# A change to a kernel

A Trainium2 kernel in Tile. Each change is traced through the code before it is run; then its result is given, and at the end why.

## The inputs

From the reference program:

~~~python
D_MODEL = 1024
BATCH = 1
SEQ = 512
DEPTH = 2
N_EVEN = (DEPTH + 1) // 2
N_ODD = DEPTH // 2
EPS = 1e-6
NEG_INF = -1e30
Q_BLOCK = 128
FOX_WIDTH = D_MODEL // 2
FOX_HEAD_DIM = 64
FOX_HEADS = FOX_WIDTH // FOX_HEAD_DIM
SC_WIDTH = D_MODEL - FOX_WIDTH
SC_GROUPS = SC_WIDTH // 64
SC_K = 3
AB_IN = 3 * FOX_WIDTH + FOX_HEADS + 3 * SC_WIDTH
LRU_WIDTH = D_MODEL
LRU_BW = 256
LRU_BLOCKS = LRU_WIDTH // LRU_BW
RG_CONV_K = 4
RG_C = 8.0
RG_MIN_RAD = 0.9
RG_MAX_RAD = 0.999
MEM_LEN = 256
MEM_HEADS = 4
MEM_HEAD_DIM = D_MODEL // MEM_HEADS
D_FF = ((8 * D_MODEL // 3 + 255) // 256) * 256
D_MIX = D_MODEL
POOL_WIDTH = D_MIX // 4
POOL_WINDOWS = (2, 4, 8, 16)
POOL_GROUP_DIM = POOL_WIDTH // len(POOL_WINDOWS)
NSA_WIDTH = D_MIX - POOL_WIDTH
N_Q_HEADS = 8
HEAD_DIM = NSA_WIDTH // N_Q_HEADS
N_KV_GROUPS = 2
HEADS_PER_GROUP = N_Q_HEADS // N_KV_GROUPS
KV_WIDTH = N_KV_GROUPS * HEAD_DIM
N_BRANCHES = 3
CMP_STRIDE = 16
CMP_BLOCK = 2 * CMP_STRIDE
SLC_BLOCK = 64
WINDOW = 512
def setup_inputs(seed=0):
    out = dict(first_inputs(seed))
    for name, value in second_inputs(seed + 1).items():
        if name != "x":
            out[name + "_2"] = value
    return out
def setup_inputs(seed=0):
    import zlib
    import numpy as np
    out = dict(_drawn_inputs(seed))
    spreads = {}
    factors = {'g_mix_post': 2.668,
     'g_cross_pre': 3.039,
     'g_cross_post': 2.722,
     'g_ffn_pre': 2.776,
     'g_ffn_post': 3.911,
     'c_conv_b': 3.164,
     'c_b_a': 39.359,
     'c_b_i': 8.0,
     'pool_scale_2': 22.623,
     'cmp_pos_k_2': 90.331,
     'cmp_k_w1_2': 2.841,
     'cmp_k_w2_2': 2.874,
     'cmp_pos_v_2': 33.072,
     'ln1_b_2': 3.445,
     'b_gate_2': 2.855}
    for name, (base, spread) in spreads.items():
        noise = np.random.default_rng([zlib.crc32(name.encode()), seed]).standard_normal(out[name].shape)
        drawn = base * np.exp(spread * noise) if base else spread * noise
        out[name] = jnp.asarray(drawn.astype(out[name].dtype))
    for name, factor in factors.items():
        out[name] = (out[name] * factor).astype(out[name].dtype)
    return out
~~~

## The kernel

This version passes the check below. Parts that the changes do not touch are left out, as marked.

~~~python
from contextlib import ExitStack
import numpy as np
import concourse.bass as bass
import concourse.tile as tile
from concourse import mybir
from concourse._compat import with_exitstack
F32 = mybir.dt.float32
F32R = mybir.dt.float32r
AF = mybir.ActivationFunctionType
OP = mybir.AluOpType
AX = mybir.AxisListType
P = 128
T = 512
NT = T // P
D = 1024
ND = D // P
# ... lines 17 to 22 left out
DFF = 2816
# ... lines 24 to 38 left out
ROWS = [((k * P, P, 0),) for k in range(ND)]
# ... lines 40 to 60 left out
        ent.append(((n,), ND, lambda i, n=n: _cols(i[n][0])))
# ... lines 62 to 69 left out
            ent.append(((n, l), HD2, lambda i, n=n, l=l: _rows(i[n][l])))
    q = np.arange(P)
    ent.append((("ident",), P, lambda i: np.eye(P, dtype=np.float32)))
    ent.append((("causal",), P, lambda i: np.where(q[:, None] >= q[None, :], 0.0, NEG).astype(np.float32)))
    ent.append((("hm8",), 8, lambda i: (q[:, None] % 32 == np.arange(8)[None, :]).astype(np.float32)))
    ent.append((("hm4",), 4, lambda i: np.where(q[:, None] // 32 == np.arange(4)[None, :], 0.5, 0.0).astype(np.float32)))
    win = np.where(q < 64, [[2], [8]], [[4], [16]]).astype(np.float32)
    ent.append((("invw",), 2, lambda i: (1.0 / win).T.astype(np.float32)))
    ent.append((("rc16",), 32, lambda i: (1.0 / np.minimum(np.arange(1, 17)[None, None, :], win.T[:, :, None])).reshape(P, 32).astype(np.float32)))
    t = np.arange(4)[None, :, None] * P + q[:, None, None]
    n = np.arange(32)[None, None, :]
    ok = ((16 * n + 31 <= t) & (n < 31)).reshape(P, P)
    ent.append((("cadd",), P, lambda i: np.where(ok, 0.0, NEG).astype(np.float32)))
    ent.append((("cmul",), P, lambda i: ok.astype(np.float32)))
    at, o = {}, 0
    for key, n, _ in ent:
        at[key] = (o, n)
        o += n
    return ent, at, o
def _kt(name, idx, rows, c0, cn):
    return tuple((name, idx, r, rn, c0, cn, 0, P * j) for j, (r, rn) in enumerate(rows))
def _full(k0, n, base=0, step=P):
    return [(base + (k0 + j) * step, step) for j in range(n)]
def _pieces(base, tile):
    return tuple((base + HD2 * s + f, n, r) for s, f, n, t, r in PACK if t == tile)
def _width(key):
    w = max(b[7] + b[5] for b in key)
    return w + (-w) % P if w < UNIT else w
def _pack(order, inp):
    out = np.zeros((len(order), P, UNIT), np.float32)
    for u, key in enumerate(order):
        for name, idx, r, rn, c, cn, to_r, to_c in key:
            out[u, to_r:to_r + rn, to_c:to_c + cn] = inp[name][idx][r:r + rn, c:c + cn]
    return out
class _Weights:
    def __init__(self, nc, pool, src, order, record):
        self.nc, self.pool, self.src, self.order, self.record = nc, pool, src, order, record
        self.loaded, self.split, self.used = 0, 0, 0
        self.stage, self.parts, self.high, self.held = {}, {}, [], set()
        self.behind = lambda: None
    def _ahead(self, loads, splits):
        nc, pool = self.nc, self.pool
        n = len(self.order)
        splits = min(splits, n, min(self.held, default=self.used) + WBUFS)
        loads = min(loads, n)
        while self.split < splits or (self.loaded < loads and self.loaded - self.split <= LOADS):
            if self.loaded < loads and self.loaded - self.split <= LOADS:
                i = self.loaded
                w = _width(self.order[i])
                s = pool.tile([P, UNIT], F32, tag="ws", bufs=LOADS + 1, name=f"ws{i}")
                nc.sync.dma_start(s[:, :w], self.src[i, :, :w])
                self.stage[i] = s
                self.loaded += 1
                continue
            i = self.split
            w = _width(self.order[i])
            s = self.stage.pop(i)
            h = pool.tile([P, UNIT], F32R, tag="wh", bufs=WBUFS, name=f"wh{i}")
            l = pool.tile([P, UNIT], F32R, tag="wl", bufs=WBUFS, name=f"wl{i}")
            nc.scalar.activation(h[:, :w], s[:, :w], AF.Copy)
            self.high.append((i, l[:, :w], s[:, :w], h[:, :w]))
            self.parts[i] = (h, l)
            self.split += 1
    def _low(self, upto):
        while self.high and self.high[0][0] <= upto:
            _, l, s, h = self.high.pop(0)
            self.nc.vector.tensor_tensor(l, s, h.bitcast(F32), op=OP.subtract)
    def boost(self, n=1):
        if not self.record:
            self._low(self.split - 1)
            self._ahead(self.split + n + LOADS, self.split + n)
    def start(self):
        if not self.record:
            self._ahead(LOADS + 1, 0)
    def take(self, key, hold=False, ahead=AHEAD):
        i = self.used
        if hold:
            self.held.add(i)
        if self.record:
            self.order.append(key)
            self._ahead(i + 1, i + 1)
        else:
            assert self.order[i] == key, (i, key, self.order[i])
            self._low(i + ahead - 1)
            self._ahead(i + 1 + ahead + LOADS, i + 1 + ahead)
        self._low(i)
        self.used += 1
        self.behind()
        h, l = self.parts.pop(i)
        return (h, l, i) if hold else (h, l)
    def release(self, units):
        self.held -= {u[2] for u in units}
def _run_all(gen):
    try:
        while True:
            next(gen)
    except StopIteration as e:
        return e.value
def _weave(main, fill, rate):
    due = 0.0
    for _ in main:
        due += rate
        while due >= 1.0:
            due -= 1.0
            next(fill, None)
    for _ in fill:
        pass
class _Stages:
    def __init__(self):
        self.live = []
    def tick(self):
        self.live = [g for g in self.live if next(g, self) is not self]
    def add(self, gen):
        if next(gen, self) is not self:
            self.live.append(gen)
    def flush(self):
        while self.live:
            self.tick()
class _Group:
    def __init__(self, core, keysets, rhs, rows, parts):
        self.c, self.rhs, self.rows, self.parts, self.n = core, rhs, rows, parts, len(keysets)
        self.keys = list(zip(*keysets))
        self.at = [(i, j) for i, keys in enumerate(self.keys) for j in range(_width(keys[0]) // P)]
        self.units, self.pss = {}, None
    def step(self, part, k):
        c = self.c
        self.pss = self.pss or [c.ps() for _ in range(self.n)]
        i, j = self.at[k]
        several = len(self.parts) > 1
        if part == 0 and j == 0:
            self.units[i] = [c.W.take(key, True, 0 if several else AHEAD) for key in self.keys[i]]
        (t0, t1), r = self.parts[part], self.rows[k]
        b = [x[:, t0:t1] for x in self.rhs(k)]
        w = slice(P * j, P * j + P)
        for ps, u in zip(self.pss, self.units[i]):
            c.mm3(ps[:, t0:t1], (u[0][:r, w], u[1][:r, w]), b, k == 0, k == len(self.rows) - 1)
        if part == len(self.parts) - 1 and self.at[k + 1:k + 2] != [(i, j + 1)]:
            c.W.release(self.units.pop(i))
class _Products:
    def __init__(self, core, keys, rhs, rows, grouped):
        self.c, self.keys, self.rhs, self.rows, self.grouped = core, keys, rhs, rows, grouped
        self.done = 0
    def step(self):
        if self.done == 0:
            self.group = _Group(self.c, [self.keys(m) for m in range(self.grouped)], self.rhs, self.rows, ((0, T),))
        self.group.step(0, self.done)
        self.done += 1
    def early(self, chunks, there):
        c, behind = self.c, [None, None]
        for k in chunks + [None, None]:
            while k is not None and not there(k):
                yield "out"
            yield "out"
            last, ready = behind
            if last is not None:
                c.lo(c.hl[:, last], c.y[:, last], c.hh[:, last])
            if k is not None:
                c.hi(c.hh[:, k], c.y[:, k])
            if ready is not None:
                yield "unit"
                self.step()
            behind = [k, last]
    def full(self):
        if self.grouped:
            while self.done < len(self.rows):
                self.step()
            yield from enumerate(self.group.pss)
        for m in range(self.grouped, ND - TAIL):
            yield m, _run_all(self.c.lin(self.keys(m), self.rhs, self.rows))
    def tail(self):
        c, tiles, K = self.c, {}, len(self.rows)
        for half, (t0, t1) in enumerate(HALVES):
            for m in range(ND - TAIL, ND):
                if half == 0:
                    tiles[m] = c.ps(), [c.W.take(key, True) for key in self.keys(m)]
                ps, units = tiles[m]
                at = [(u, slice(P * j, P * j + P)) for u, key in zip(units, self.keys(m)) for j in range(_width(key) // P)]
                for k in range(K):
                    (wh, wl, _), w = at[k]
                    r = self.rows[k]
                    c.mm3(ps[:, t0:t1], (wh[:r, w], wl[:r, w]), [x[:, t0:t1] for x in self.rhs(k)], k == 0, k == K - 1)
                if half == 1:
                    c.W.release(units)
                yield half, m, ps
class _Squares:
    def __init__(self, core):
        self.c, self.parts = core, None
    def add(self, m, src, t0, t1):
        c, act = self.c, self.c.nc.scalar.activation
        if self.parts is None:
            self.parts = [c.t("acc", 2), c.t("sq", 2)]
        if m in (0, ND - 1):
            act(self.parts[m > 0][:, t0:t1], src, AF.Square)
            return
        acc, sq = self.parts[0][:, t0:t1], c.t()[:, t0:t1]
        act(sq, src, AF.Square)
        c.nc.gpsimd.tensor_tensor(acc, acc, sq, op=OP.add)
class _Rms:
# ... lines 268 to 287 left out
    def steps(self):
        c, nc, g = self.c, self.c.nc, self.g
        rest = None
        for half, (t0, t1) in enumerate(HALVES):
            for k in range(ND):
                x, t, hh = c.x[:, k, t0:t1], c.t()[:, t0:t1], c.hh[:, k, t0:t1]
# ... lines 294 to 296 left out
                c.hi(hh, x, 1.0 if g is None else g[:, k:k + 1])
# ... lines 298 to 303 left out
    def _low(self, k, t0, t1):
        c, nc, g = self.c, self.c.nc, self.g
        x, hh, hl = c.x[:, k, t0:t1], c.hh[:, k, t0:t1], c.hl[:, k, t0:t1]
        if g is None:
            c.lo(hl, x, hh)
            nc.gpsimd.tensor_scalar(x, x, ALPHA, 1.0, op0=OP.mult, op1=OP.mult)
        else:
            nc.vector.scalar_tensor_tensor(hl, x, g[:, k:k + 1], hh.bitcast(F32), op0=OP.mult, op1=OP.subtract)
            self.x2.add(k, x, t0, t1)
class _LayerNorm:
# ... lines 314 to 316 left out
    def tile(self, m, ps, t0, t1):
        c, nc = self.c, self.c.nc
        x, src = c.x[:, m, t0:t1], ps[:, t0:t1]
        if self.scale is None:
# ... lines 321 to 325 left out
        if m == 1:
# ... lines 327 to 329 left out
            for k in range(ND):
                on = nc.vector if k < 2 else nc.gpsimd
                on.tensor_tensor(c.x[:, k], c.x[:, k], shift, op=OP.subtract)
# ... lines 333 to 344 left out
    def factors(self, half):
# ... lines 346 to 350 left out
        nc.vector.tensor_tensor(v, e, v, op=OP.subtract)
# ... lines 352 to 356 left out
    def steps(self):
        c, nc = self.c, self.c.nc
        rest = None
        for half, (t0, t1) in enumerate(HALVES):
            R, C = self.RC[half][:, :HALF], self.RC[half][:, HALF:]
            for k in range(ND):
# ... lines 363 to 366 left out
                nc.vector.tensor_tensor(t, t, C, op=OP.subtract)
                nc.gpsimd.tensor_scalar(f, t, g, b, op0=OP.mult, op1=OP.add)
                if self.out is not None:
                    nc.sync.dma_start(self.out[k * P:(k + 1) * P, t0:t1], f)
                else:
                    nc.scalar.activation(c.hh[:, k, t0:t1], t, AF.Identity, scale=g, bias=b)
# ... lines 373 to 379 left out
    def _low(self, k, f, t0, t1):
        c = self.c
        c.lo(c.hl[:, k, t0:t1], f, c.hh[:, k, t0:t1])
        c.nc.gpsimd.tensor_scalar(c.x[:, k, t0:t1], f, ALPHA, 1.0, op0=OP.mult, op1=OP.mult)
class _Core:
    def __init__(self, ctx, tc, w, pv, ramp, xT, memT, out, order, record):
# ... lines 386 to 390 left out
        main = ctx.enter_context(tc.tile_pool(name="main", bufs=1))
# ... lines 392 to 396 left out
        self.hh = main.tile([P, ND, T], F32R, name="hh")
        self.hl = main.tile([P, ND, T], F32R, name="hl")
# ... lines 399 to 403 left out
        self.W = _Weights(nc, wpool, w, order, record)
        self.bg = _Stages()
        self.W.behind = self.bg.tick
# ... lines 407 to 410 left out
        self.W.start()
# ... lines 412 to 431 left out
    def lo(self, out, src, hi):
        self.nc.vector.tensor_tensor(out, src, hi.bitcast(F32), op=OP.subtract)
    def hi(self, out, src, scale=1.0):
        self.nc.scalar.activation(out, src, AF.Copy, scale=scale)
    def split(self, h, l, src):
        self.hi(h, src)
        self.lo(l, src, h)
    def cut(self, k):
        self.W.boost()
        self.split(self.hh[:, k], self.hl[:, k], self.y[:, k])
# ... lines 442 to 447 left out
    def h(self, k, rows=P, c0=0, c1=T):
        return self.hh[:rows, k, c0:c1], self.hl[:rows, k, c0:c1]
    def lin(self, keys, rhs, rows, M=P, N=T, tag="ps"):
        ps = None
        k, K = 0, len(rows)
        for key in keys:
            yield "unit"
            ps = ps or self.ps(tag)
            wh, wl = self.W.take(key)
# ... lines 457 to 493 left out
    def factor(self, sums, products):
        next(products)
        next(products)
        r = self.rstd(sums)
        d = self.diag(r, NT)
        ps = _run_all(products)
# ... lines 500 to 504 left out
    def prenorm(self, g):
        sums = _Squares(self)
        for c in range(ND):
            x = self.x[:, c]
            self.hi(self.hh[:, c], x, g[:, c:c + 1])
            self.nc.vector.scalar_tensor_tensor(self.hl[:, c], x, g[:, c:c + 1], self.hh[:, c].bitcast(F32),
                                                op0=OP.mult, op1=OP.subtract)
            sums.add(c, x, 0, T)
        return sums.parts
    def join(self, products, post, first, hooks={}):
        for m, ps in products.full():
# ... lines 516 to 518 left out
        tail = products.tail()
# ... lines 520 to 525 left out
        def advance(n):
            nonlocal done
            while done < n:
                next(steps)
                self.W.boost()
                done += 1
        for j, (_, m, ps) in enumerate(tail):
            advance(J["pre"][j])
            post.tile(m, ps, HALF, T)
            self.W.boost(J['boost'])
# ... lines 536 to 541 left out
        if first is None:
# ... lines 543 to 557 left out
    def out(self, name, idx, rows, order, rhs=None, grouped=GROUPED):
        keys = lambda m: [tuple((name, idx, r, n, m * P, P, to, P * j) for j, k in enumerate(order[k0:k0 + 4])
                                for r, n, to in rows[k]) for k0 in (0, 4)]
        return _Products(self, keys, rhs or (lambda k: self.h(order[k])), [P] * ND, grouped)
    def ffn_keys(self, l, gate, up, j):
        return [self.lin_keys(name, l, c0 + j * P) for name, c0 in (gate, up)]
    def ffn(self, l, gate, up, down, first, sums, done, post, nxt):
        nc = self.nc
        def hidden(pg, pu, hh, hl, R):
            th, a, b = self.t(), self.t(), self.t()
            g = pg
            if R is not None:
# ... lines 570 to 575 left out
            yield
            if R is not None:
                nc.vector.tensor_tensor(b, b, R, op=OP.mult)
            self.hi(hh, b)
            yield
            self.lo(hl, b, hh)
        R = None
        with self.tc.tile_pool(name="ffn", bufs=1) as pool:
            for p, (j0, n) in enumerate(PARTS):
                hh = pool.tile([P, 8, T], F32R, tag="hidh", name=f"hidh{p}")
                hl = pool.tile([P, 8, T], F32R, tag="hidl", name=f"hidl{p}")
                rows = [P] * ND
                tiles = [keys for j in range(n) for keys in self.ffn_keys(l, gate, up, j0 + j)]
                if sums is not None and p == 0:
                    ps, _, R = self.factor(sums, self.lin(tiles[4], self.h, rows))
                    first, R = first + [ps], self.keep(R)
                for j in range(n):
                    pg, pu = (first.pop(0) if first else _run_all(self.lin(tiles[2 * j + i], self.h, rows)) for i in range(2))
                    self.bg.add(hidden(pg, pu, hh[:, j], hl[:, j], R))
                self.bg.flush()
                keys = lambda m: [_kt(down, l, _full(j0 + k0, min(4, n - k0)), m * P, P) for k0 in range(0, n, 4)]
                rhs = lambda k: (hh[:, k], hl[:, k])
                if p < len(PARTS) - 1:
                    for m in range(ND):
                        done(m, p, _run_all(self.lin(keys(m), rhs, [P] * n)))
            return self.join(_Products(self, keys, rhs, [P] * n, 0), post, nxt)
    def ffn1(self, l, first, state, post, nxt):
        nc = self.nc
        def done(m, p, ps):
            y = self.y[:, m]
            if p == 0:
                nc.scalar.activation(y, ps, AF.Copy, scale=0.5)
            else:
                nc.vector.scalar_tensor_tensor(y, ps, 0.5, y, op0=OP.mult, op1=OP.add)
        return self.ffn(l, ("w_ffn_gu", 0), ("w_ffn_gu", DFF), "w_ffn_down", first, state, done, post, nxt)
    def ffn2(self, l, n, first, post, nxt):
        def done(m, p, ps):
            x = self.x[:, m]
            self.nc.vector.scalar_tensor_tensor(x, ps, 0.25, x, op0=OP.mult, op1=OP.add)
# ... lines 615 to 621 stand in the diff
        self.kind = next(gen, None)
    def step(self):
        self.kind = next(self.gen, None)
    def units(self):
        while self.due >= 1.0 and self.kind == "unit":
            self.due -= 1.0
            self.step()
    def finish(self):
        while self.kind:
            self.step()
def _pipe(jobs, ready=lambda n: None, fills=()):
    live, n = [], 0
    jobs = list(jobs)
    while n < len(jobs) or live:
        work = []
        for fill, due in fills:
            fill.due += due(n)
            if fill.kind == "out":
                work.append((OUT, fill.step))
            work.append((FILL, fill.units))
        if n < len(jobs):
            ready(n)
            live.append(jobs[n])
        for job in list(live):
            now = next(job, None)
            if now is None:
                live.remove(job)
            else:
                work += now
        for _, f in sorted(work, key=lambda w: w[0]):
            f()
        n += 1
class _Attention:
    def __init__(self, core, pool, stride, chunks, probs=5):
        self.c, self.pool, self.stride, self.chunks, self.probs = core, pool, stride, chunks, probs
    def tile(self, scores, i, n, turned, gate=None, last=None, aside=lambda: None):
        c, nc = self.c, self.c.nc
        m, z, r = c.s(1), c.s(1), c.s(1)
        box = {}
        def start():
            box["s"] = scores()
        def largest():
            nc.vector.tensor_reduce(m, box["s"][:, :n], axis=AX.X, op=OP.max, negate=True)
            aside()
        def exp():
            p = box["p"] = self.pool.tile([P, n], F32, tag=f"p{n}" if self.chunks == 2 else "p",
                                              bufs=self.probs, name="p")
            nc.scalar.activation(p, box["s"][:, :n], AF.Exp, bias=m, accum_out=z)
        def factor():
            p = box["p"]
            nc.vector.reciprocal(r, z)
            if gate is not None:
                nc.vector.tensor_tensor(r, r, gate, op=OP.mult)
            nc.gpsimd.tensor_scalar(p, p, r, 1.0, op0=OP.mult, op1=OP.mult)
        def turn():
            ps = box["t"] = c.ps()
            for k in range(n // P):
                nc.tensor.transpose(ps[:, k * P:(k + 1) * P], box["p"][:, k * P:(k + 1) * P], c.ident)
        def high():
            if not turned:
                w = self.stride * (self.chunks - 1) + T
                turned[:] = [self.pool.tile([P, w], F32R, tag=f"pt{x}", name=f"pt{x}") for x in "hl"]
            box["src"] = box["t"][:, :n].rearrange("p (k q) -> p k q", q=P)
            box["view"] = []
            for pt in turned:
                base = pt[:, i * P:i * P + P]
                box["view"].append(bass.AP(tensor=base.tensor, offset=base.offset,
                                           ap=[base.ap[0], [self.stride, n // P], [1, P]]))
            nc.scalar.activation(box["view"][0], box["src"], AF.Copy)
        yield [(SCORES, start)]
        yield [(MAX, largest), (EXP, exp)]
        yield [(FACTOR, factor)]
        for _ in range(self.probs - 4):
            yield []
        yield [(TURN, turn)]
        yield [(HIGH, high), (LOW, lambda: c.lo(box["view"][1], box["src"], box["view"][0]))]
        if last is not None:
            values, take = last
            yield [(VALUES, values)]
            yield [(AFTER, take)]
    def keys(self, turned, k, q0):
        o = self.stride * k
        return [pt[:, o + q0:o + T] for pt in turned]
def log1p_exp(c, out, e, s2):
    nc = c.nc
    nc.vector.tensor_scalar(out, e, 2.0, None, op0=OP.add)
    nc.vector.reciprocal(out, out)
    nc.vector.tensor_tensor(out, out, e, op=OP.mult)
    nc.vector.tensor_tensor(s2, out, out, op=OP.mult)
    nc.vector.tensor_scalar(e, s2, 2.0 / 17, None, op0=OP.mult)
    yield
    for n in (15, 13, 11, 9, 7, 5, 3):
        nc.vector.scalar_tensor_tensor(e, e, 2.0 / n, s2, op0=OP.add, op1=OP.mult)
    yield
    nc.vector.scalar_tensor_tensor(out, e, 2.0, out, op0=OP.add, op1=OP.mult)
def fox(c, state):
    nc = c.nc
    name = "ab_w_in"
    with c.tc.tile_pool(name="fox", bufs=1) as pool:
        vh = pool.tile([P, NT, FOXW], F32R, name="vh")
        vl = pool.tile([P, NT, FOXW], F32R, name="vl")
        kz = [[[pool.tile([P, T], F32R, name=f"kz{i}{a}{x}") for x in "hl"] for a in "ab"] for i in range(2)]
# ... lines 724 to 733 left out
        fh, fl = c.W.take(tuple((name, 0, k * P, P, f0, 8, 0, 8 * k) for k in range(ND)))
        for k in range(ND):
            wh, wl = c.W.take(((name, 0, k * P, P, 2 * FOXW, FOXW, 0, 0),))
# ... lines 737 to 740 left out
        def forget():
# ... lines 742 to 760 left out
            nc.vector.tensor_tensor(z, z, a, op=OP.subtract)
# ... lines 762 to 772 left out
            nc.vector.tensor_tensor(nmov[32:64], stat[32:64].bitcast(F32), ps[32:64], op=OP.subtract)
            nc.gpsimd.memset(nmov[64:], 1.0)
            nc.vector.tensor_tensor(stat[96:], ps[96:], stat[96:].bitcast(F32), op=OP.subtract)
# ... lines 776 to 781 left out
        for t in range(NT):
            c.hi(vh[:, t], pv[t], r[:, t:t + 1])
            nc.vector.scalar_tensor_tensor(vl[:, t], pv[t], r[:, t:t + 1], vh[:, t].bitcast(F32),
                                           op0=OP.mult, op1=OP.subtract)
        q = {}
        state_ = {"pairs": 0}
        def project(p, ps=None):
            if ps is None:
# ... lines 790 to 793 left out
            q[p] = [pool.tile([P, T], F32R, tag=f"q{x}", bufs=2, name=f"q{x}") for x in "hl"]
            c.split(q[p][0], q[p][1], t)
# ... lines 796 to 799 left out
            for a in range(2):
                h, l = kz[p % 2][a]
                half = slice(64 * a, 64 * a + 64)
                c.split(h[half], l[half], t[half])
# ... lines 804 to 827 left out
        def filling():
# ... lines 829 to 831 left out
            yield from products.early(order[:-1], taken.__contains__)
        order, taken = [4, 5, 6, 7, 0, 1, 2, 3], {4, 5, 6, 7}
        products = c.out("ab_w_out", 0, ROWS, order)
# ... lines 835 to 876 left out
        c.cut(3)
        fill.finish()
    return products
class _Memory:
    def __init__(self, c, l, pool):
# ... lines 882 to 884 left out
        self.h = [pool.tile([P, ND, MEM], F32R, name=f"mem{x}") for x in "hl"]
        src = c.memT.rearrange("(c p) t -> p c t", p=P)
        acc = pool.tile([P, MEM], F32, name="macc")
        for k in range(ND):
# ... lines 889 to 892 left out
            nc.vector.scalar_tensor_tensor(self.h[1][:, k], m, g[:, k:k + 1], self.h[0][:, k].bitcast(F32),
                                           op0=OP.mult, op1=OP.subtract)
# ... lines 895 to 912 left out
    def project(self, h):
# ... lines 914 to 916 left out
        for m in range(2):
            k = 0
            for key in c.lin_keys("w_xkv", self.l, h * 256 + m * P):
                yield "unit"
                wh, wl = c.W.take(key)
# ... lines 922 to 927 left out
        for k0 in range(0, ND, 2):
            yield "unit"
            pv = pv or [c.ps(), c.ps()]
            wh, wl = c.W.take(tuple(("w_xkv", self.l, (k0 + j) * P, P, D + h * 256, 256, 0, 256 * j) for j in range(2)))
# ... lines 932 to 938 left out
    def take_k(self, h):
        c, nc = self.c, self.c.nc
        pk, ts = self.raw[h][0], []
        self.k[h] = [self.pool.tile([P, 2, MEM], F32R, tag=f"k{x}", bufs=2, name=f"k{x}") for x in "hl"]
# ... lines 943 to 948 left out
        for m in range(2):
            c.lo(self.k[h][1][:, m], ts[m], self.k[h][0][:, m])
    def take_v(self, h):
        c, nc = self.c, self.c.nc
        pv = self.raw.pop(h)[1]
        self.v[h] = [self.pool.tile([P, 2, MEM], F32R, tag=f"v{x}", bufs=2, name=f"v{x}") for x in "hl"]
# ... lines 955 to 958 left out
        for t in range(2):
            nc.vector.scalar_tensor_tensor(vl[:, t], pv[t][:, :MEM], self.rk[:, t:t + 1], vh[:, t].bitcast(F32),
                                           op0=OP.mult, op1=OP.subtract)
def cross(c, l, mem, first, state, pool):
# ... lines 963 to 966 left out
    def keep_q(h, m, ps, low):
        if m == 0:
            q[h] = [pool.tile([P, 2, T], F32R, tag=f"q{x}", bufs=2, name=f"q{x}") for x in "hl"]
# ... lines 970 to 974 left out
        low.tensor_tensor(ql, t, qh.bitcast(F32), op=OP.subtract)
    def between(products):
        yield
        next(products)
        yield
        next(products)
        next(products)
# ... lines 982 to 993 left out
    products = c.out("w_xo", l, ROWS, list(range(ND)))
    done = {"h": 1}
    def filling():
# ... lines 997 to 1009 left out
        yield from products.early([0, 1, 2, 3, 4, 5], taken.__contains__)
# ... lines 1011 to 1042 left out
    fill.due = 2.0
    _pipe(jobs, ready, [(fill, lambda n: 2.0 if n < 5 else 2.4 if n < 15 else 0.6 if n < 24 else 0)])
    for k in range(6, ND):
        c.cut(k)
    fill.finish()
    return products
def rglru(c, first, state):
    nc = c.nc
    rows = [P] * ND
    with c.tc.tile_pool(name="lru", bufs=1) as pool:
# ... lines 1053 to 1073 left out
        def convolve(m, ps):
            b, j = divmod(m, 2)
            if j == 0:
                us[b] = [pool.tile([P, 2, T], F32R, tag=f"u{x}", bufs=2, name=f"u{x}") for x in "hl"]
# ... lines 1078 to 1089 left out
            on = nc.gpsimd if m < 6 else nc.vector
            on.tensor_tensor(us[b][1][:, j], v, us[b][0][:, j].bitcast(F32), op=OP.subtract)
        def gates(b):
            th = {}
            for n in ("c_w_a", "c_w_i"):
                key = tuple((n, (0, b), k * P, P, m * P, P, 0, (2 * m + k) * P) for m in range(2) for k in range(2))
                wh, wl = c.W.take(key)
# ... lines 1097 to 1101 left out
            def chain():
                for m in range(2):
                    o = 2 * b + m
                    for n, bias, to in (("c_w_a", ba, tt), ("c_w_i", bi, g)):
                        x = to[o] = pool.tile([P, T], F32, tag="tt" if to is tt else "g", bufs=5, name="gate")
# ... lines 1107 to 1115 left out
                for o in (2 * b, 2 * b + 1):
                    nc.vector.tensor_scalar(tt[o], tt[o], -1e-30, -1.0 / 16, op0=OP.min, op1=OP.mult)
                    nc.vector.scalar_tensor_tensor(g[o], a[o], 1.0, g[o], op0=OP.add, op1=OP.mult)
                if b == 0:
                    return
                yield
                batch = range(4) if b == 1 else range(2 * b, 2 * b + 2)
                for o in batch:
                    nc.scalar.activation(tt[o], tt[o], AF.Sqrt)
                for o in batch:
                    yield
                    nc.vector.tensor_tensor(g[o], g[o], tt[o], op=OP.mult)
                    nc.vector.tensor_tensor_scan(tt[o], a[o], g[o], 0.0, op0=OP.mult, op1=OP.add)
                    if b == 1:
                        nc.gpsimd.tensor_tensor(c.y[:, o], c.y[:, o], tt[o], op=OP.mult)
            c.bg.add(chain())
        def gate(m, ps, later=0):
            v = c.y[:, m]
            nc.vector.tensor_tensor(v, ps, R, op=OP.mult)
            for _ in range(later + 1):
                yield
            s = c.t()
            nc.scalar.activation(s, v, AF.Square, scale=GELU_C ** 0.5)
            yield
            nc.vector.scalar_tensor_tensor(s, s, 1.0, v, op0=OP.add, op1=OP.mult)
            yield
            nc.scalar.activation(s, s, AF.Tanh, scale=GELU_S)
            yield
            nc.vector.scalar_tensor_tensor(v, s, 1.0, v, op0=OP.add, op1=OP.mult)
        c.bg.add(factors())
        ps, _, R = c.factor(state, c.lin(c.lin_keys("c_w_in", 0, D), c.h, rows))
        R = c.keep(R)
        for m in range(4):
            c.bg.add(gate(m, first[m], 3 * m))
        for m in range(ND):
            c.bg.add(convolve(m, ps if m == 0 else project(D, m)))
            if m in (3, 5, 7):
                gates(m // 2 - 1)
# ... lines 1154 to 1160 stand in the diff
                for k in range(2):
                    c.split(pre[0][0][:, k], pre[0][1][:, k], c.y[:, k])
# ... lines 1163 to 1169 stand in the diff
        part(2)
        products.step()
        part(3)
        last(4)
        products.step()
        pre.clear()
        c.bg.tick()
        last(5)
        c.bg.tick()
        products.step()
        c.bg.tick()
        last(6)
        c.bg.flush()
        products.step()
        last(7)
        products.step()
        part(0)
        part(1)
    return products
def nsa(c, l, first, post, nxt):
    nc = c.nc
    name = "w_in_2"
    rows = [P] * ND
    H = slice(0, HD2)
    scale = HD2 ** -0.5
    with c.tc.tile_pool(name="nsa", bufs=1) as pool:
        pair = lambda shape, n: [pool.tile(shape, F32R, name=f"{n}{x}") for x in "hl"]
        ks, kw = pair([P, 2, 32 + T], "ks"), pair([P, 2, T], "kw")
        v = pair([P, NT, 384], "v")
        vc = [pair([P, NT, HD2], f"vc{g}") for g in range(2)]
        gates = pool.tile([P, NT, 24], F32, name="gates")
        hg = [pool.tile([P, 2, 32], F32, name=f"hg{j}") for j in range(2)]
        for x in hg:
            nc.gpsimd.memset(x, 0.0)
        products = c.out("w_out_2", l, [_pieces(256 + 4 * HD2 * g, t) for g in range(2) for t in range(3)]
                         + [((0, P, 0),), ((P, P, 0),)], [6, 7, 0, 1, 2, 3, 4, 5])
        q = {}
        def keep(t, ps=None):
            if ps is None:
                ps = yield from c.lin(c.packed(name, l, SW, t), c.h, rows)
            to = [([x[f:f + n, s % 2, 32:] for x in ks] if s < 2 else [x[f:f + n, s % 2] for x in kw], ps[r:r + n])
                  for s, f, n, u, r in PACK if u == t]
            def take():
                yield
                for (h, lw), src in to:
                    c.hi(h, src)
                yield
                for (h, lw), src in to:
                    c.lo(lw, src, h)
            c.bg.add(take())
        def queries(j):
            g, t = divmod(j, 3)
            cols = [256 + HD2 * (4 * g + s) for s in range(4)]
            ps = yield from c.lin(c.packed(name, l, cols, t), c.h, rows, tag="Y")
            yield "out"
            to = []
            for s, f, n, u, r in PACK:
                if u == t:
                    h = 4 * g + s
                    if h not in q:
                        q[h] = [pool.tile([P, T], F32R, tag=f"q{x}", bufs=3, name=f"q{x}") for x in "hl"]
# ... lines 1231 to 1236 stand in the diff
            raw, ab, done = c.y, ({}, {}), []
            for s, f, n, t, r in PACK:
                nc.scalar.activation(raw[f:f + n, s], first[t][r:r + n], AF.Copy)
            def block(j, ab, pos, half):
                t = c.t()[H, :496].rearrange("p (l n) -> p l n", n=31)
                s = raw[H, j].rearrange("p (n l) -> p l n", l=16)[:, :, half:half + 31]
                ps = pos[H, 16 * half:16 * half + 16, None].to_broadcast([HD2, 16, 31])
                nc.vector.tensor_tensor(t, s, ps, op=OP.add)
                yield
                g = j % 2
                h, lw = (x[H, :, 31 * g:31 * g + 31] for x in ab[half])
                c.hi(h, t)
                yield
                c.lo(lw, t, h)
            def blocks(kv, half):
                pos = c.pv(("cmp_pos_k_2", "cmp_pos_v_2")[kv], l)
                ab[kv][half] = [cmp.tile([P, 16, 62], F32R, tag=f"b{half}{x}", name=f"b{half}{x}") for x in "hl"]
                for g in range(2):
                    c.bg.add(block(2 * kv + g, ab[kv], pos, half))
            def compress(kv, n, then):
                ps = c.ps()
                for l0 in range(0, 32, 4):
                    yield "unit"
                    wh, wl = c.W.take(_kt(n, l, _full(l0, 4, 0, HD2), 0, HD2))
                    for i in range(l0, l0 + 4):
                        w = slice(P * (i - l0), P * (i - l0) + HD2)
                        c.mm3(ps[:62, :HD2], [x[H, i % 16] for x in ab[kv][i // 16]], (wh[H, w], wl[H, w]), i == 0, i == 31)
                    if l0 % 16 == 12 and kv == 0:
                        blocks(1, l0 // 16)
                c.bg.add(gelu(ps[:62, :HD2], hg[kv], then))
            def gelu(x, to, then):
                s, th, y = (c.t()[:62, :HD2] for _ in range(3))
                yield
                nc.scalar.activation(s, x, AF.Square, scale=GELU_C ** 0.5)
                yield
                nc.vector.scalar_tensor_tensor(s, s, 1.0, x, op0=OP.add, op1=OP.mult)
                yield
                nc.scalar.activation(th, s, AF.Tanh, scale=GELU_S)
# ... lines 1275 to 1285 left out
            def keys_out(hg):
# ... lines 1287 to 1293 left out
                nc.vector.scalar_tensor_tensor(ks[1][H, :, :32], src, 0.5, ks[0][H, :, :32].bitcast(F32),
                                               op0=OP.mult, op1=OP.subtract)
                done.append(True)
            def values_out(hg):
# ... lines 1298 to 1303 left out
                for low in range(2):
                    for g in range(2):
                        for b in range(4):
                            w = c.pv("hm4")[:, b:b + 1]
                            s = ps[:, HD2 * g:HD2 * g + HD2]
                            if low:
                                nc.vector.scalar_tensor_tensor(vc[g][1][:, b], s, w, vc[g][0][:, b].bitcast(F32),
                                                               op0=OP.mult, op1=OP.subtract)
# ... lines 1312 to 1314 left out
            def values(t, ps):
# ... lines 1316 to 1319 left out
                c.lo(v[1][:, t], ps[:, :384], v[0][:, t])
# ... lines 1321 to 1323 left out
            def pool_sums(m, ps):
# ... lines 1325 to 1331 left out
                for w, part in ((1, 0), (2, 64)) if m == 0 else ((1, 0), (2, 0), (4, 0), (8, 64)):
                    yield
                    src, dst = z[cur], z[1 - cur]
                    r = slice(part, P)
                    nc.vector.tensor_tensor(dst[r, 16:], src[r, 16:], src[r, 16 - w:16 + T - w], op=OP.add)
                    if part:
                        nc.vector.tensor_copy(dst[:part, 16:], src[:part, 16:])
# ... lines 1339 to 1342 left out
                nc.vector.scalar_tensor_tensor(d, win, c.pv("invw")[:, m:m + 1], u, op0=OP.mult, op1=OP.subtract)
                nc.vector.tensor_tensor(d[:, :16], win[:, :16], c.pv("rc16")[:, 16 * m:16 * m + 16], op=OP.mult)
                nc.vector.tensor_tensor(d[:, :16], d[:, :16], u[:, :16], op=OP.subtract)
                yield
                dd = [cmp.tile([P, T], F32R, tag=f"d{x}", name=f"d{x}") for x in "hl"]
                c.hi(dd[0], d)
                yield
                c.lo(dd[1], d, dd[0])
# ... lines 1351 to 1355 left out
            def mix(m):
                wh, wl = c.W.take(tuple(("pool_w_2", (l, 2 * m + i), 0, 64, 0, 64, 64 * i, 64 * i) for i in range(2)))
# ... lines 1358 to 1371 left out
            for k in range(ND):
                wh, wl = c.W.take(((name, l, k * P, P, 1600, 192, 0, 0), (name, l, k * P, P, 1984, 192, 0, 192),
# ... lines 1374 to 1385 left out
        with c.tc.tile_pool(name="attend", bufs=1) as ap:
# ... lines 1387 to 1389 left out
            def job(h, b, i):
# ... lines 1391 to 1429 left out
                gate = gates[:, i, 3 * h + br:3 * h + br + 1]
                return at.tile(scores, i, n, turned, gate, (values, take) if i == NT - 1 else None, aside)
            def compressed(h):
                g = h // 4
                m, z = c.s(4), c.s(4)
                bc = lambda x: x[:, :, None].to_broadcast([P, NT, 32])
                pc = [ap.tile([P, P], F32R, tag=f"pc{x}", bufs=2, name=f"pc{x}") for x in "hl"]
                box = {}
                def largest():
                    e = box["e"] = es[h]
                    box["f"] = e.rearrange("p t n -> p (t n)")
                    nc.vector.tensor_reduce(m, e, axis=AX.X, op=OP.max)
                    nc.vector.tensor_tensor(e, e, bc(m), op=OP.subtract)
                def factor():
                    e = box["e"]
                    nc.vector.tensor_tensor(box["f"], box["f"], c.pv("cmul"), op=OP.mult)
                    nc.vector.tensor_reduce(z, e, axis=AX.X, op=OP.add)
                    nc.vector.tensor_scalar(z, z, 1e-30, None, op0=OP.max)
                    nc.vector.reciprocal(z, z)
                    nc.vector.tensor_tensor(z, z, gates[:, :, 3 * h], op=OP.mult)
                    nc.vector.tensor_tensor(e, e, bc(z), op=OP.mult)
                def turn():
                    box["t"] = c.ps()[:, :P]
                    nc.tensor.transpose(box["t"], box["f"], c.ident)
                def values():
                    for i in range(NT):
                        c.mm3(yp[h][H, i * P:i * P + P], [x[:, i] for x in vc[g]], pc, False, False)
                yield [(MAX, largest)]
                yield []
                yield [(EXP, lambda: nc.scalar.activation(box["f"], box["f"], AF.Exp))]
                yield []
                yield [(AFTER, factor)]
                yield []
                yield [(TURN, turn)]
                yield [(HIGH, lambda: c.hi(pc[0], box["t"])), (LOW, lambda: c.lo(pc[1], box["t"], pc[0]))]
                yield [(VALUES, values)]
            jobs = []
            for h in range(8):
                s, w = ([job(h, b, i) for i in range(NT)] for b in "sw")
                jobs += s + [compressed(h)] + w + [iter(())]
            def filling():
                for j in range(1, 6):
                    yield from queries(j)
                yield from products.early([6, 7, 0, 1, 2, 3, 4], taken.__contains__)
            qs = _Fill(filling())
            due = lambda n: n % 5 == 3 and n < 80 and n not in (18, 23)
            qs.due = 1.0
            qs.units()
            _pipe(jobs, lambda n: c.bg.tick() if n < 10 else c.bg.flush(), [(qs, due)])
            c.cut(5)
            qs.finish()
        return c.join(products, post, nxt)
def _program(c, stages):
    pv = c.pv
    kinds = [("fox", 0), ("cross", 0), ("ffn1", 0), ("rglru", 1), ("cross", 1), ("ffn1", 1)]
    kinds += [(n, l) for l in range(DEPTH) for n in ("ffn2a", "nsa", "ffn2b")]
    kinds = kinds[:stages]
    def first(i):
        if i + 1 >= len(kinds):
            return None
        kind, l = kinds[i + 1]
        lin = c.lin_keys
        if kind == "cross":
            return [lin("w_xq", l, m * P) for m in range(4)]
        if kind == "rglru":
            return [lin("c_w_in", 0, m * P) for m in range(4)]
        if kind == "nsa":
            return [c.packed("w_in_2", l, KV, t) for t in range(3)] + [c.packed("w_in_2", l, SW, 0)]
        gate, up = (("w_ffn_gu", 0), ("w_ffn_gu", DFF)) if kind == "ffn1" else (
            (f"ffn{1 + (kind == 'ffn2b')}_w_{n}_2", 0) for n in ("gate", "up"))
        return [keys for j in range(2) for keys in c.ffn_keys(l, gate, up, j)]
    state, pss = c.prenorm(pv("g_mix_pre", 0)), None
    pools = ExitStack()
    for i, (kind, l) in enumerate(kinds):
        end = i == len(kinds) - 1
        if kind in ("fox", "rglru"):
            products = fox(c, state) if kind == "fox" else rglru(c, pss, state)
            pool = pools.enter_context(c.tc.tile_pool(name="cross", bufs=1))
            mem = _Memory(c, l, pool)
            post = _Rms(c, pv("g_mix_post", l), pv("g_cross_pre", l))
            pss = c.join(products, post, first(i), {4: mem.sums, 5: mem.factors})
        elif kind == "cross":
            products = cross(c, l, mem, pss, state, pool)
            pools.close()
            post = _Rms(c, pv("g_cross_post", l), pv("g_ffn_pre", l))
            pss = c.join(products, post, first(i))
        elif kind == "ffn1":
            post = _Rms(c, pv("g_ffn_post", l), None if l else pv("g_mix_pre", 1), True)
            pss = c.ffn1(l, pss, state, post, first(i))
        else:
            n = {"ffn2a": 1, "nsa": 2, "ffn2b": 3}[kind]
            post = _LayerNorm(c, pv(f"ln{n}_g_2", l), pv(f"ln{n}_b_2", l), None if n == 2 else 0.25,
                              c.out_ap if end and stages is None else None)
# ... lines 1523 to 1527 left out
    if stages is not None:
# ... lines 1529 to 1563 left out
~~~

## The check

Each version is built for the chip and then run in the instruction-level simulator with its race detector on. The run must end, and the outputs must be finite and agree with the reference within bounds. A version can fail by a data race, a semaphore race, a deadlock, NaN or inf, wrong values, a read of memory that it has not written, or a refusal by the build. The simulator fills memory that was never written with NaN and refuses most reads of bytes that still belong to an earlier tile. Tile gives a tile its slot at its first write; tiles of one tag take their slots in the order in which the code first writes them, while other ready work may be reordered; a deadlock over slots is found when the kernel is built. The race detector takes semaphore waits and drains, with what follows from them, as order. Queue order serves between TensorE's matmuls and transposes, except in the row-tile case below; on another engine it does not order a compute instruction's write after an earlier compute instruction's read, whatever the distance. It also counts as data races, when nothing orders them, two engines on one PSUM bank and 32-partition quadrant, reads included; two matmuls from different row tiles of one tiling mode into one bank and quadrant; and two Pool instructions in which different Q7 cores both read or both write the same 16 partitions, the cores being counted from each operand's start partition. A wait on an engine's compute instruction covers its earlier compute instructions. Most reads of SBUF or PSUM bytes last written under another tensor's name are refused, padding included.

## Change 1, to the kernel above

~~~diff
--- before.py
+++ after.py
@@ -615,7 +615,7 @@
         return self.ffn(l, (f"ffn{n}_w_gate_2", 0), (f"ffn{n}_w_up_2", 0), f"ffn{n}_w_down_2", first, None, done, post, nxt)
 TURN, SCORES, VALUES, FILL = 0, 1, 2, 3
 HIGH, EXP = 0, 1
-MAX, FACTOR, LOW, AFTER, OUT = 0, 1, 2, 3, 4
+FACTOR, LOW, MAX, AFTER, OUT = 0, 1, 2, 3, 4
 class _Fill:
     def __init__(self, gen):
         self.gen, self.due = gen, 0.0
@@ -1154,7 +1154,7 @@
         pre = {}
         def rhs(k):
             return [x[:, k] for x in pre[0]] if k < 2 and pre else c.h(k)
-        products = c.out("c_w_out", 0, ROWS, list(range(ND)), rhs, 4)
+        products = c.out("c_w_out", 0, ROWS, list(range(ND)), rhs, 3)
         for m in range(4, ND):
             if m == ND - 1:
                 pre[0] = [pool.tile([P, 2, T], F32R, tag=f"u{x}", bufs=2, name=f"u{x}") for x in "hl"]
@@ -1163,7 +1163,7 @@
             c.bg.add(gate(m, project(0, m)))
             if m == 4:
                 gates(3)
-        part = lambda k: c.split(c.hh[:, k], c.hl[:, k], c.y[:, k])
+        part = c.cut
         def last(k):
             nc.vector.tensor_tensor(c.y[:, k], c.y[:, k], tt[k], op=OP.mult)
             part(k)
@@ -1231,6 +1231,7 @@
                     to.append(([x[f:f + n] for x in q[h]], ps[r:r + n]))
             for (h, lw), src in to:
                 c.hi(h, src, scale)
+            yield "out"
             for (h, lw), src in to:
                 nc.vector.scalar_tensor_tensor(lw, src, scale, h.bitcast(F32), op0=OP.mult, op1=OP.subtract)
         with c.tc.tile_pool(name="cmp", bufs=1) as cmp:
~~~

### Trace

1. The diff by hunk.
   - Priorities: `MAX, FACTOR, LOW` go from 0, 1, 2 to `FACTOR=0, LOW=1, MAX=2`. AFTER and OUT stay 3 and 4, HIGH and EXP stay 0 and 1. This touches the sort in `_pipe`.
   - rglru, `c.out(..., 3)`: the grouped outputs drop from 4 to 3. It touches PSUM tiles from `c.ps()` and held weight units.
   - rglru, `part = c.cut`: the split of `y[:, k]` into `hh`, `hl` is preceded by `W.boost()`. Tags `ws`, `wh`, `wl`.
   - nsa queries: `yield "out"` stands between the `hi` and low writes of `q`, which are read from PSUM tag `Y`.

2. How the priorities order code. In each trip `_pipe` gathers `work += now` and runs `for _, f in sorted(work, key=lambda w: w[0])`. The number alone decides the order in which the closures emit instructions, except among equal numbers, where the list order stands.

3. Pairs inside one yield of `_Attention.tile`.
   - `[(HIGH, high), (LOW, lambda ...)]`: HIGH is 0 and LOW is 1. `high` builds `box["view"]` before the lambda uses it, so this holds.
   - `[(FACTOR, factor)]` stands alone, one trip after exp.
   - `[(MAX, largest), (EXP, exp)]`: formerly 0 then 1, now 2 then 1. Does `exp` need anything from `largest`?

4. Yes. `largest` emits `nc.vector.tensor_reduce(m, box["s"][:, :n], ..., negate=True)`. `exp` emits `nc.scalar.activation(p, box["s"][:, :n], AF.Exp, bias=m, accum_out=z)`. The generator opens with `m, z, r = c.s(1), c.s(1), c.s(1)`, and no printed line writes `m` before `largest`.

5. By hand, with nsa's first jobs. Trip 0: job 0 yields SCORES, so `start` fills `box["s"]`. Trip 1: job 0 yields MAX and EXP, job 1 yields SCORES. The sorted list has EXP(1), SCORES(1), MAX(2): `exp` emits the activation with bias `m`, then job 1's scores, and only then does `largest` write `m`. In a middle trip the same holds for whichever job is at its second yield, and for the last job too. Dependencies follow code order, so the activation has no producer for `m`; the reduce becomes a write after that read.

6. What does the activation read? A tile gets its slot at its first write, and here the read comes before it. The body of `c.s` is left out; if it rotates a tag, the bytes are either never written or belong to an earlier tile. No value of this job's maximum can be there. The ScalarE bias pointer is a real [P,1] read per partition. Could this be only wrong numbers? Unwritten bytes are NaN-filled and a read of an earlier tile's bytes is refused, so the read itself is caught first.

7. `compressed` is separate: `(MAX, largest)` stands alone, two trips before EXP. It is unaffected.

8. Grouped 3. `_Group` takes `len(keysets)` = 3, so `self.pss` has 3 tiles and 3 held units per key index. `full` enumerates those 3, then `range(3, ND - TAIL)` covers output 3. The record pass rewrites `order` with the same code, so `assert self.order[i] == key` agrees. Fewer banks and fewer held units are in use. Steps 0 to 7 still complete the eight `rows`.

9. `part = c.cut`. It makes the same `split` after `boost()`. Splits are bounded by `min(self.held, default=self.used) + WBUFS`, so no held `wh` slot is claimed beyond the ring. `boost` calls `_low(self.split - 1)` first, so pending low parts are emitted ahead of new stages. `cut(0)` and `cut(1)` come after `pre.clear()` and all eight steps, as `part(0)` and `part(1)` did.

10. Query delay. Is the low part of `q` late? After `qs.units()` with due 1.0, the second unit of j=1 falls at trip 3, `hi` at trip 4, low at trip 5; head 1 starts at trip 10. For j=2, units at 8 and 13 put the low at 15, before 20. For j=3, 18 and 23 are skipped, so units at 28 and 33 put it at 35, before head 4 at 40. This assumes two units a query; `packed` is left out. `to` and `ps` remain in the generator, so the source is still the same `Y` tile.

11. Weighing. Steps 8 to 10 show no fault in the printed lines. The inversion of steps 4 to 6 is certain on every schedule, since it is in emission order, and it hits every `tile` job that runs through `_pipe`. A refusal by the build over a slotless tile is a lesser possibility, as are NaN or wrong values if stale bytes were tolerated. The forecast is a read of memory not yet written, at the bias `m` of the first attention softmax.

Verdict before the run: it reads memory that it has not written, or goes out of bounds (chance of passing: 2 in 100).

### Result

The version read memory that it had not written, or went out of bounds.

~~~text
RuntimeError: Attempt to read data for sbuf tensor s_647 (id: 125) accessed memory that's uninitialized
~~~

## Trying a fix

Steps 4 to 6 found this fault: s_647 is likely the bias `m` from `c.s(1)`, read by `exp` at EXP=1 before `largest` at MAX=2 writes it. The repair must emit MAX before its EXP; a tie at 1 does so and still leaves FACTOR and LOW ahead.

~~~diff
--- before.py
+++ after.py
@@ -616,5 +616,5 @@
 TURN, SCORES, VALUES, FILL = 0, 1, 2, 3
 HIGH, EXP = 0, 1
-FACTOR, LOW, MAX, AFTER, OUT = 0, 1, 2, 3, 4
+FACTOR, LOW, MAX, AFTER, OUT = 0, 1, 1, 3, 4
 class _Fill:
     def __init__(self, gen):
~~~

`sorted` is stable and `live` keeps older jobs first, so each job's MAX precedes its EXP, an older job's LOW precedes both, and the younger job's SCORES follow. HIGH still precedes LOW. The PSUM order stays close to the passing kernel's. What remains is a fault hidden behind the first: the later query low part holding a `Y` tile, or `boost` in rglru. Steps 8 to 10 make either unlikely, though left-out lines matter. Chance of passing: 85 in 100.

The patched version passed the check.

The run confirms that placing `MAX` level with `EXP` removes the refused read, and that nothing hidden behind it fails the check; the patched version was not run on a chip. It cures the fault, since the stable sort keeps the list order on a tie. It gives up the reduce's place behind the younger job's SCORES. `HIGH, EXP = 0, 2` is another place to mend. The other hunks were not tested alone.

## Why change 1 failed

`_pipe` emits closures in the order of `sorted(work, key=lambda w: w[0])`, and dependencies follow emission. Two closures yielded in one trip must therefore sort writer first, or tie with the writer first in the list. `MAX` 0 against `EXP` 1 protected the pair before the change.

A chip would be harmed too (not run). The activation computes `func(scale * in + bias)` with whatever bytes lie at `m`, and no wait makes it follow the reduce. A modest stale bias would cancel between `p` and `z`, but arbitrary bytes can overflow or underflow the exponential.

The trace in hindsight. The forecast was right, and steps 4 to 6 decided it; the sorted list EXP(1), SCORES(1), MAX(2) recounts correctly.

Step 9 is false at "all eight steps": five `products.step()` calls stand before `part(0)`, two of them before `pre.clear()`, and `full` runs the remaining three.

Step 8's "covers output 3" rests on `TAIL`, which is left out. Step 10 rests on two units a query, as it says; its trips 5, 15 and 35 recount correctly. The patched version passes with those hunks in place, so none of them hid a second fault that the check finds. Step 6 left the body of `c.s` open, and the result settles that the bytes were unwritten. The doubts about a build refusal and about NaN or wrong values arising first are settled as well.

To carry over. When a change renumbers priorities that sort emission, check every pair yielded in the same trip, across all three priority lists, for a writer that now sorts behind its reader.
